# A change to a kernel

A Trainium2 kernel in raw Bass. Each change is traced through the code before it is run; then its result is given, and at the end why.

## The inputs

From the reference program:

~~~python
D_MODEL = 1024
BATCH = 1
SEQ = 512
DEPTH = 1
DEC_BATCH = 1
DEC_SEQ = 32
PAST_LEN = 128
CHUNK = 64
N_HEADS = D_MODEL // 128
HEAD_DIM = 64
V_DIM = 2 * HEAD_DIM
QK_WIDTH = N_HEADS * 2 * HEAD_DIM
V_WIDTH = N_HEADS * V_DIM
ROT_DIM = HEAD_DIM // 4
ROPE_THETA = 500000.0
ATTN_SCALE = HEAD_DIM ** -0.5
Q_BLOCK = 128
POOL_WINDOWS = (2, 4, 8, 16)
N_POOL_GROUPS = 4
POOL_WIDTH = D_MODEL // 2
POOL_GROUP_DIM = POOL_WIDTH // N_POOL_GROUPS
POOL_BUF = max(POOL_WINDOWS) - 1
N_EXPERT_GROUPS = 4
EXPERTS_PER_GROUP = 4
N_EXPERTS = N_EXPERT_GROUPS * EXPERTS_PER_GROUP
EXPERT_TOP_K = 2
EXPERT_HIDDEN = D_MODEL // 2
IN_WIDTH = POOL_WIDTH + 2 * QK_WIDTH + V_WIDTH + 2 * D_MODEL
IN_SPLITS = (POOL_WIDTH, POOL_WIDTH + QK_WIDTH, POOL_WIDTH + 2 * QK_WIDTH, POOL_WIDTH + 2 * QK_WIDTH + V_WIDTH)
RMS_EPS = 1e-6
kernel_name = 'hybrid_pool_diffattn_hiermoe_stream_step'
~~~

The reference program's inputs, by name, type and shape:

~~~text
x_prompt: float32 [1, 512, 1024]
x_sample: float32 [1, 32, 1024]
cache_k: float32 [1, 1, 128, 8, 128]
cache_v: float32 [1, 1, 128, 8, 128]
state_pool: float32 [1, 1, 15, 512]
norm_mix_g: float32 [1, 1024]
w_in: float32 [1, 1024, 5632]
b_gate: float32 [1, 2048]
lambda_q1: float32 [1, 64]
lambda_k1: float32 [1, 64]
lambda_q2: float32 [1, 64]
lambda_k2: float32 [1, 64]
subln_g: float32 [1, 128]
pool_w: float32 [1, 4, 128, 128]
pool_scale: float32 [1, 512]
w_pool_branch: float32 [1, 512, 1024]
w_attn_branch: float32 [1, 1024, 1024]
w_out: float32 [1, 1024, 1024]
norm_ffn_g: float32 [1, 1024]
w_router_group: float32 [1, 1024, 4]
b_router_group: float32 [1, 4]
w_router_expert: float32 [1, 4, 1024, 4]
b_router_expert: float32 [1, 4, 4]
w_expert_gate: float32 [1, 16, 1024, 512]
w_expert_up: float32 [1, 16, 1024, 512]
w_expert_down: float32 [1, 16, 512, 1024]
final_norm_g: float32 [1024]
~~~

## The kernel

This version passes the check below. Parts that the changes do not touch are left out, as marked.

~~~python
import math
from contextlib import ExitStack
import concourse.bass as bass
import numpy as np
from concourse import mybir
F32 = mybir.dt.float32
F32R = mybir.dt.float32r
I32 = mybir.dt.int32
ALU = mybir.AluOpType
ACT = mybir.ActivationFunctionType
AX = mybir.AxisListType
P = 128
D = 1024
KD = D // P
SEQ, DEC, PAST = 512, 32, 128
TOK = SEQ + DEC
HALF = TOK // 2
NT = 5
# ... lines 19 to 27 left out
EXPERTS, EG, EPG, HID = 16, 4, 4, 512
# ... lines 29 to 31 left out
TILES_PER_EXPERT = -(-TOK // P)
ROWS = TILES_PER_EXPERT * EXPERTS
TILE_COLS = TILES_PER_EXPERT + 1
TAIL = 2
NO_ROW = 1024
UP_BANKS = (1, 7)
UW = BUF + SEQ + BUF + DEC
US = BUF + SEQ + BUF
SLOT = 1024
RA, S, RM = 4, 4, 24
C_ID, C_COS, C_SIN, C_INV, C_TRI, C_ONE = 0, 128, 288, 448, 508, 636
C_IOTA, C_VAL, C_LIST, C_STEP, C_TILE, C_NONE, C_SLOT, C_W = (
    764, 780, 785, 795, 799, 805, 806, 934)
def constants():
# ... lines 46 to 48 left out
    pos[4] = np.concatenate([np.arange(SEQ - LAST, SEQ), PAST + np.arange(DEC)])
    inv = np.power(np.float32(THETA), -np.arange(0, ROT, 2, dtype=np.float32) / np.float32(ROT)).astype(np.float32)
    ang = (pos.astype(np.float32)[..., None] * inv).astype(np.float32)
    for col, f in ((C_COS, np.cos), (C_SIN, np.sin)):
        t = np.broadcast_to(f(ang)[:, :, None, :], (NT, P, 4, ROT // 2)).transpose(1, 0, 2, 3)
# ... lines 54 to 62 left out
    tok = np.arange(NT * P).reshape(NT, P).T.astype(np.float32)
    tok[:, 4] = np.arange(SEQ - LAST, TOK)
    tok, valid = tok[:, ORDER], valid[:, ORDER]
    for k in range(2):
        c[:, C_LIST + NT * k:C_LIST + NT * (k + 1)] = valid * (tok - NO_ROW)
    c[:, C_STEP:C_STEP + TILES_PER_EXPERT - 1] = P * np.arange(1, TILES_PER_EXPERT)
    c[:, C_TILE:C_TILE + TILE_COLS] = np.arange(TILE_COLS) % TILES_PER_EXPERT
# ... lines 70 to 72 left out
def build(nc, a, o):
    base0 = nc.sbuf_base
    base0 = (base0 + 63) // 64 * 64
    K = 1024
# ... lines 77 to 89 left out
    with ExitStack() as ctx:
        sem = lambda n: ctx.enter_context(nc.semaphore(n))
# ... lines 92 to 95 left out
        cst = small("cst", [P, C_W])
# ... lines 97 to 115 left out
        idi = small("idi", [P, ROWS + 2], I32)
# ... lines 117 to 123 left out
        keep = small("keep", [P, NT])
        kept = small("kept", [P, NT], I32)
        ids = small("ids", [P, 1], I32)
# ... lines 127 to 135 left out
        kh = hr("kh", [P, SEQ], F32R)
        kl = hr("kl", [P, SEQ], F32R)
# ... lines 138 to 166 left out
        xg = r3("xg", [P, 2, D])
        xh = r3("xh", [P, KD, P], F32R)
        xl = r3("xl", [P, KD, P], F32R)
        slot_hot = at("slot_hot", r3.pos[0], [P, 2, NT, P], F32R)
# ... lines 171 to 174 left out
        item_w = at("item_w", r3.pos[0], [P, 2, 2, NT, TILE_COLS * EXPERTS], F32R)
        yb = r3("yb", [P, 2, D])
        oht = r3("oht", [P, 2, NT, EXPERTS])
# ... lines 178 to 193 left out
        ra = [r5(f"ra{i}", [P, NT, EXPERTS]) for i in range(4)]
# ... lines 195 to 197 left out
        ge = r5("ge", [P, 2, NT, TILE_COLS])
        lw = r5("lw", [P, ROWS])
# ... lines 200 to 205 left out
        item_hot = at("item_hot", 195 * K, [P, 2, NT, TILE_COLS, EXPERTS], F32R)
# ... lines 207 to 218 left out
        ps = ctx.enter_context(nc.psum_tensor("ps", [P, 8, 512], F32))
# ... lines 220 to 238 left out
        ab_sum, ab_hi, ab_lo, o_mm, o_ev = (sem(n) for n in (
            "ab_sum", "ab_hi", "ab_lo", "o_mm", "o_ev"))
        gb_in, h2_done, h2_mm, h2_ev, lg_mm, gd_done, ge_done, sel_done, pos_mm, hot_done, ls_mm, id_done, xg_clear = (
            sem(n) for n in ("gain_in", "h2_done", "h2_mm", "h2_ev", "lg_mm", "gd_done", "ge_done",
                             "sel_done", "pos_mm", "hot_done", "list_mm", "id_done", "xg_clear"))
# ... lines 244 to 251 left out
        g_in = [sem(f"gather_in{i}") for i in range(2)]
        y_out = [sem(f"y_out{i}") for i in range(2)]
        Y0 = (3 * 16, 2 * 16)
        EXTRA = (ROWS - EXPERTS) // 2
# ... lines 256 to 260 left out
        ids_done, f_late = sem("ids_done"), sem("f_late")
        acc_in, wgt_done, lw_mm, lw_done = sem("acc_in"), sem("wgt_done"), sem("lw_mm"), sem("lw_done")
        y15_sum, rs15, y15_done = sem("last_sum"), sem("last_scale"), sem("last_done")
        g_ch, s_ch = sem("gather_copy"), sem("scatter_copy")
        id_m = cst[:, C_ID:C_ID + P]
# ... lines 266 to 278 left out
                job("pl", 1, [a["pool_w"][0].rearrange("g c e -> c g e")])
                jobs.insert(len(jobs) - 2, ("pl", 0, [len(ws) - 1]))
            if i == 3:
                jobs.append(("last", 0, []))
        for i in range(4):
            job("pA", i, [columns(a["w_pool_branch"][0], 256 * i, 0)])
        H0 = len(ws)
        GB0 = H0 + 4 * HEADS
        AB0 = GB0 + 8
        O0 = AB0 + 8
        NCH = O0 + 8
        LAST_ROWS, MAP = (next(j for j, (s, i, _) in enumerate(jobs) if (s, i) == v) for v in (("last", 0), ("pl", 1)))
        act_jobs = [j for j, (s, _, _) in enumerate(jobs) if s != "pA"]
        dve_jobs = [j for j, (s, _, _) in enumerate(jobs) if s in ("pl", "pA")]
        count = lambda js, j: sum(1 for v in js if v <= j)
        WH = 768
        GROUPS = ((0, 2), (1, 4), (3,))
        NGR = len(GROUPS)
        PLACE = {0: 384, 2: 0, 1: 0, 4: 256, 3: 0}
        def keys_at(t):
            return slice(PLACE[t], PLACE[t] + (P * (t + 1) if t < 4 else 2 * P))
        FINAL = (4, 0, 1, 2, 3)
        AT_BANKS = (4, 6, 4, 6, 4)
        TOKEN_PARTS = (slice(0, 2 * P), slice(2 * P, TOK))
        LAST_TILE = ORDER[-1]
        HALVES = (slice(0, HD), slice(HD, P))
# ... lines 305 to 311 stand in the diff
            return WH if n < GB0 else SLOT
        def later_source(n):
            if n < AB0:
                m, q = divmod(n - GB0, 2)
                return columns(w_in, GATE0 + D + 256 * m, 4 * q)
            if n < O0:
                m, q = divmod(n - AB0, 2)
                return columns(a["w_attn_branch"][0], 256 * m, 4 * q)
            m, q = divmod(n - O0, 4)
            return a["w_out"][0][2 * P * q:2 * P * (q + 1), 512 * m:512 * (m + 1)].rearrange("(k p) n -> p k n", p=P)
        def head_source(h, k):
            return w_in[P * k:P * (k + 1), Q0:Q0 + 3 * D].rearrange(
                "p (s h c) -> p s h c", s=3, h=HEADS)[:, :, h, :]
        def arrival(n):
            return raw_in[n % RA], 16 * sum(1 for m in range(n + 1) if m % RA == n % RA and not H0 <= m < GB0)
        def raw_view(n, src):
            d = rawA[:, n % RA, 0:words(n)]
            return d.rearrange("p (k n) -> p k n", k=src.shape[1])
        new_k, new_v = o["new_k_prompt"][0, 0], o["new_v_prompt"][0, 0]
        new_ks, new_vs = o["new_k_sample"][0, 0], o["new_v_sample"][0, 0]
        moe_src = (a["w_expert_gate"][0], a["w_expert_up"][0], a["w_expert_down"][0])
        def split_slot(n):
            if n < O0:
                return wh[:, n % S, :], wl[:, n % S, :]
            m, q = divmod(n - O0, 4)
            if q < 2:
# ... lines 338 to 342 left out
        def _(sp):
# ... lines 344 to 351 left out
            sp.dma_start(x[0:LAST, 4, :], xp[SEQ - LAST:SEQ]).then_inc(x_in[4], 16)
# ... lines 353 to 355 left out
            sp.dma_start(cst[:, P:C_W], a["cst"][:, P:C_W]).then_inc(cst_in, 16)
# ... lines 357 to 429 left out
                                 moe_src[1][e, 4 * P * q:4 * P * (q + 1), 256 * half:256 * (half + 1)].rearrange(
                                     "(k p) n -> p k n", p=P)).then_inc(m_raw[slot], 16)
                else:
                    sp.dma_start(d, moe_src[2][e, P * (c - 8):P * (c - 7), :]).then_inc(m_raw[slot], 16)
            for n in range(O0, NCH):
                load(n, later_source(n))
            sp.wait_ge(ab_lo, 6)
            early = [4] + list(range(9, RM - 2))
            for s in early:
                moe_load(s, s // 12, s % 12)
            sp.wait_ge(o_mm, NT)
            for s in range(4):
                moe_load(s, s // 12, s % 12)
            def start_sums(i):
                t = ORDER[i]
                sp.wait_ge(o_ev, NT + i + 1)
                dst, r = (acc_rows[t * P:(t + 1) * P], slice(0, P)) if t < 4 else (acc_rows[SEQ:TOK], slice(LAST, P))
                sp.dma_start(dst, x[r, t, :]).then_inc(acc_in, 16)
            for i in range(NT - 1):
                start_sums(i)
            sp.wait_ge(o_mm, 2 * NT)
            for s in range(4, 9):
                if s not in early:
                    moe_load(s, s // 12, s % 12)
            start_sums(NT - 1)
            sp.wait_ge(h2_done, NT)
# ... lines 456 to 464 stand in the diff
                moe_load(slot, e, c)
            with sp.Fori(0, EXPERTS // 2 - 1) as ip:
                for par in range(2):
                    for c in range(12):
                        next_load(12 * par + c, 2 * ip + 2 + par, c, 24 * ip + 24 + 12 * par + c)
            sp.wait_ge(id_done, 1)
            more = sp.value_load(over[0:1, 0:1], min_val=0, max_val=1)
            with sp.If(more > 0):
                with sp.Fori(0, (ROWS - EXPERTS) // 2) as eh:
                    first = sp.snap((2 * eh) % EXPERTS)
                    for par in range(2):
                        for c in range(12):
                            next_load(12 * par + c, first + par, c, 12 * EXPERTS + 24 * eh + 12 * par + c)
            pairs = sp.snap(more * EXTRA + EXPERTS // 2)
            sp.wait_ge(m_lo, 24 * pairs - 12)
            sp.wait_ge(y_out[0], 16 * pairs + Y0[0])
            sp.dma_start(fy[LAST:P, 4], acc_rows[SEQ:TOK]).then_inc(fy_in[4], 16)
            for t in range(4):
                sp.dma_start(fy[:, t], acc_rows[P * t:P * (t + 1)]).then_inc(fy_in[t], 16)
            for j, t in enumerate(FINAL[:2]):
                dst, r = (o["y_prompt"][0, t * P:(t + 1) * P], slice(0, P)) if t < 4 else (o["y_sample"][0], slice(LAST, P))
                sp.wait_ge(f_done, j + 1)
                sp.dma_start(dst, ob[r, t, :]).then_inc(f_out, 16)
            sp.wait_ge(f_out, 16 * 2)
            sp.wait_ge(f_late, 16 * 3)
            sp.wait_ge(kv_out, 64 * HEADS)
            sp.wait_ge(y_out[1], 16 * pairs + Y0[1] + 16)
        @block.gpsimd
        def _(pool):
            def gather(i, par, c=None):
                c = i if c is None else c
                pool.tensor_copy(idn[:, par:par + 1], idi[:, bass.ds(c, 1)]).then_inc(g_ch, 1)
                pool.wait_ge(g_ch, i - 1)
                pool.sem_inc(p_go, 1)
                fetch(par, idn[:, par:par + 1])
            def fetch(par, rows):
                pool.indirect_dma_start(xg[:, par, :], None, h2d[:, :], bass.IndirectOffsetOnAxis(ap=rows, axis=0),
                                        bounds_check=TOK - 1, oob_is_err=False).then_inc(g_in[par], 16)
            def scatter(i, ip, par, c=None):
                c = i if c is None else c
                pool.tensor_copy(ydn[:, par:par + 1], idi[:, bass.ds(c, 1)]).then_inc(s_ch, 1)
                pool.wait_ge(s_ch, i + 1)
                pool.sem_inc(p_go, 1)
                pool.wait_ge(y_ev, 2 * i + 3)
                pool.sem_inc(p_go, 1)
                pool.wait_ge(y_out[1 - par], 16 * ip + Y0[1 - par] + 16 * par)
                pool.sem_inc(p_go, 1)
                pool.indirect_dma_start(acc_rows[:, :], bass.IndirectOffsetOnAxis(ap=ydn[:, par:par + 1], axis=0),
# ... lines 513 to 526 stand in the diff
            pool.wait_ge(id_done, 1)
            for par in range(2):
                fetch(par, idi[:, par:par + 1])
# ... lines 530 to 535 stand in the diff
                    c = None if ahead is None else ahead + par
                    pool.wait_ge(xg_mm, i + 2)
                    pool.sem_inc(p_go, 1)
                    gather(i + 2, par, c)
                    scatter(i, ip, par)
            with pool.Fori(0, EXPERTS // 2 - 2) as ip:
                pair(ip)
            pair(EXPERTS // 2 - 2, pool.snap(more * -2 * EXTRA + ROWS - 2))
            with pool.If(more > 0):
                with pool.Fori(EXPERTS // 2 - 1, ROWS // 2 - 1) as ip:
                    pair(ip)
            ip = pool.snap(more * EXTRA + EXPERTS // 2 - 1)
            pool.wait_ge(xg_mm, 2 * ip + 2)
            pool.sem_inc(p_go, 1)
            scatter(2 * ip, ip, 0, ROWS - 2)
            pool.wait_ge(y_out[0], 16 * ip + Y0[0] + 16)
            pool.sem_inc(p_go, 1)
            pool.indirect_dma_start(xg[:, 0, :], None, acc_rows[:, :],
                                    bass.IndirectOffsetOnAxis(ap=idi[:, ROWS - 1:ROWS], axis=0),
                                    bounds_check=TOK - 1, oob_is_err=False).then_inc(g_in[0], 16)
            def late_rows(j):
                t = FINAL[j]
                pool.wait_ge(f_done, j + 1)
                pool.indirect_dma_start(o["y_prompt"][0], bass.IndirectOffsetOnAxis(ap=kept[:, ORDER.index(t):ORDER.index(t) + 1], axis=0),
                                        ob[:, t, :], None, bounds_check=SEQ - 1, oob_is_err=False).then_inc(f_late, 16)
            pool.wait_ge(ids_done, 1)
# ... lines 562 to 564 left out
            pool.indirect_dma_start(o["y_prompt"][0], bass.IndirectOffsetOnAxis(ap=idi[:, ROWS - 1:ROWS], axis=0),
                                    yb[:, 0, :], None, bounds_check=SEQ - 1, oob_is_err=False).then_inc(y_out[1], 16)
            pool.indirect_dma_start(o["y_sample"][0], bass.IndirectOffsetOnAxis(ap=ids[:], axis=0),
# ... lines 568 to 571 left out
        def _(act):
# ... lines 573 to 606 left out
            act.dma_start(cst[:, C_ID:C_ID + P], a["cst"][:, C_ID:C_ID + P]).then_inc(id_in, 16)
# ... lines 608 to 630 left out
            nc.scalar.activation(U[:, :, BUF + SEQ:US], ps[:, 6, :].rearrange("p (g n) -> p g n", g=4)[:, :, 0:BUF],
# ... lines 632 to 635 left out
            for j, (stage, i, chunks) in enumerate(jobs):
# ... lines 637 to 648 left out
                if stage == "u":
                    early, late = (ps[:, b + 2 * h:b + 2 * h + 2, :] for h in range(2))
                    n1 = SEQ - U_CUT
                    nc.scalar.activation(U[:, 2 * i:2 * i + 2, BUF:BUF + U_CUT], early[:, :, 0:U_CUT], ACT.Copy)
                    nc.scalar.activation(U[:, 2 * i:2 * i + 2, BUF + U_CUT:BUF + SEQ], late[:, :, 0:n1], ACT.Copy)
# ... lines 654 to 717 left out
            def attend(g, nxt, early=None, last=False):
# ... lines 719 to 726 left out
                nc.scalar.activation(qh[:, 0:SEQ], ps[:, 5, :], ACT.Copy)
                nc.scalar.activation(kh[:], ps[:, 6, :], ACT.Copy).then_inc(tr_hi, 1)
                act.wait_ge(tr_mm, 2 * g + 2)
                nc.scalar.activation(qh[:, SEQ:TOK], ps[:, 7, LAST:P], ACT.Copy)
# ... lines 731 to 835 left out
            nc.scalar.activation(decm_hi, mA[:, :, SEQ:TOK], ACT.Copy).then_inc(ab_hi, 1)
            split_to(NCH - 1)
            def m_hi_split(n, par, c, rnd, first=False):
                slot = 12 * par + c
                act.wait_ge(m_raw[slot], 16 * (rnd + 1))
                if first:
                    act.wait_ge(o_mm, NT if c < 2 else 2 * NT)
# ... lines 843 to 916 left out
            act.wait_ge(id_done, 1)
# ... lines 918 to 922 left out
            def finish(ip):
                item(ip, 0, ROWS - 2)
# ... lines 925 to 963 left out
            with act.Else():
                with act.Fori(EXPERTS // 2 - 1, ROWS // 2 - 1) as ip:
# ... lines 966 to 968 left out
                finish(ROWS // 2 - 1)
        @block.vector
        def _(dve):
            V = nc.vector
            links = [0]
            def link(ins, base=0):
                links[0] += 1
                ins.then_inc(dch, 1)
                dve.wait_ge(dch, base + links[0])
# ... lines 978 to 996 left out
            V.memset(idi[:, ROWS:ROWS + 2], 0)
# ... lines 998 to 1029 left out
            V.tensor_tensor(wr[:], wr[:], gk[:].unsqueeze(2).broadcast_to([P, KD, EG + EXPERTS]), ALU.mult)
            dve.wait_ge(lam_e, 1)
            V.scalar_tensor_tensor(out=nlam[:], in0=lame[:, 1:2], scalar=-LAM_INIT, in1=lame[:, 0:1],
                                   op0=ALU.add, op1=ALU.subtract).then_inc(lam_done, 1)
            def pool_steps():
                dve.wait_ge(ws_act, 2)
                dve.wait_ge(st_ev, 1)
                link(V.tensor_tensor(B1[:, :, 1:UW], U[:, :, 1:UW], U[:, :, 0:UW - 1], ALU.add))
                yield
                link(V.tensor_tensor(B2[:, :, 3:UW], B1[:, 1:4, 3:UW], B1[:, 1:4, 1:UW - 2], ALU.add))
                yield
                link(V.tensor_tensor(B1[:, 2:4, 7:UW], B2[:, 1:3, 7:UW], B2[:, 1:3, 3:UW - 4], ALU.add))
                yield
                link(V.tensor_tensor(B2[:, 2, 15:UW], B1[:, 3, 15:UW], B1[:, 3, 7:UW - 8], ALU.add))
                for g, w in enumerate(WINDOWS):
                    sums = B1[:, g, :] if g % 2 == 0 else B2[:, g - 1, :]
                    inv = cst[:, C_INV + BUF * g:C_INV + BUF * (g + 1)]
                    V.tensor_tensor(dd[:, g, 0:BUF], sums[:, BUF:2 * BUF], inv, ALU.mult)
                    V.scalar_tensor_tensor(out=dd[:, g, BUF:SEQ], in0=sums[:, 2 * BUF:BUF + SEQ], scalar=1.0 / w,
                                           in1=U[:, g, 2 * BUF:BUF + SEQ], op0=ALU.mult, op1=ALU.subtract)
                    link(V.scalar_tensor_tensor(out=dd[:, g, SEQ:TOK], in0=sums[:, US:UW], scalar=1.0 / w,
# ... lines 1051 to 1093 left out
            def clamp(g, part, lk):
# ... lines 1095 to 1097 left out
                lk(V.tensor_tensor(att[:, tiles, g, :], att[:, tiles, g, :], clamped[:, tiles, :], ALU.add))
                V.tensor_scalar(clamped[:, tiles, :], att[:, tiles, g, :], CLAMP, -CLAMP, ALU.min,
                                ALU.max).then_inc(cl_done, 1)
            def probs(g, i, lk):
# ... lines 1102 to 1106 left out
                for c, t in enumerate(GROUPS[i]):
                    a0, a1 = E[i % 2][:, 0, keys_at(t)], E[i % 2][:, 1, keys_at(t)]
                    ins = V.scalar_tensor_tensor(out=a0, in0=a1, scalar=ratio[:, i % 2, c:c + 1], in1=a0,
                                                 op0=ALU.mult, op1=ALU.add)
                ins.then_inc(am_done, 1)
            def largest(g, i, lk):
# ... lines 1113 to 1118 left out
                for m in range(2):
# ... lines 1120 to 1122 left out
                    V.scalar_tensor_tensor(out=nb[:, i % 2, m, 0:n], in0=mx[:, i % 2, m, 0:n], scalar=-SCALE,
                                           in1=shift[:, m:m + 1].broadcast_to([P, n]), op0=ALU.mult,
                                           op1=ALU.add).then_inc(nb_done, 1)
# ... lines 1126 to 1129 left out
            def join_sample(g):
                dve.wait_ge(acc_ev, NT * (g + 1))
                V.tensor_tensor(qkv[LAST:P, 4, :], ps[2 * DEC:LAST, 4, 0:384], qkv[LAST:P, 4, :],
                                ALU.add).then_inc(dec_done, 1)
            def rope(g, lk):
                v = qkv[:, :, 0:256].rearrange("p t (g d) -> p t g d", g=4)
                x1, x2 = v[:, :, :, 0:8], v[:, :, :, 8:16]
                cos = cst[:, C_COS:C_COS + 160].rearrange("p (t g d) -> p t g d", t=NT, g=4)
                sin = cst[:, C_SIN:C_SIN + 160].rearrange("p (t g d) -> p t g d", t=NT, g=4)
# ... lines 1139 to 1145 left out
                V.tensor_tensor(x2, tmp[2], tmp[3], ALU.add).then_inc(rope_done, 1)
            def attend(g, nxt, lk, last=False):
# ... lines 1148 to 1151 left out
                V.tensor_tensor(ql[:, 0:SEQ], ps[:, 5, :], qh[:, 0:SEQ].bitcast(F32), ALU.subtract)
                V.tensor_tensor(kl[:], ps[:, 6, :], kh[:].bitcast(F32), ALU.subtract).then_inc(tr_lo, 1)
                dve.wait_ge(tr_hi, 2 * g + 2)
                V.tensor_tensor(ql[:, SEQ:TOK], ps[:, 7, LAST:P], qh[:, SEQ:TOK].bitcast(F32), ALU.subtract)
# ... lines 1156 to 1209 left out
            V.tensor_scalar(fin[:], ssb[:], full, 2.0 ** -20, ALU.is_lt, ALU.mult)
            V.tensor_scalar(rsa[:], rsa[:], P * EPS * SQ_SCALE, None, ALU.add).then_inc(ms_done, 1)
# ... lines 1212 to 1214 left out
            def scaled(t):
                V.tensor_tensor(att[:, t], att[:, t], rsa[:, t, :].unsqueeze(2).broadcast_to([P, HEADS, P]),
# ... lines 1217 to 1234 left out
            for m in range(4):
# ... lines 1236 to 1250 left out
                V.tensor_tensor(mA[:, 2 * m:2 * m + 2, :], mA[:, 2 * m:2 * m + 2, :], gt[:], ALU.add).then_inc(ab_sum, 1)
# ... lines 1252 to 1254 left out
            for c in range(2):
                r = lambda v: v.rearrange("p (h n) -> p h n", h=2)
                link(V.tensor_tensor(r(gt[:, c, :]), ps[:, 4 + 2 * c:6 + 2 * c, 0:HALF], r(gate[:, 6 + c, :]), ALU.mult))
                V.tensor_tensor(mA[:, 6 + c, :], mA[:, 6 + c, :], gt[:, c, :], ALU.add).then_inc(ab_sum, 1)
# ... lines 1259 to 1263 left out
            V.tensor_copy(decm_lo, ml[:, :, SEQ:TOK].bitcast(F32)).then_inc(ab_lo, 1)
            split_to(NCH - 4)
            def add_half(s):
                m, i = divmod(s, NT)
                t, hs = ORDER[i], slice(512 * m, 512 * m + 512)
                dve.wait_ge(o_mm, s + 1)
                if t < 4:
                    V.tensor_tensor(x[:, t, hs], ps[:, s % 4, :], x[:, t, hs], ALU.add).then_inc(o_ev, 1)
                else:
                    link(V.tensor_tensor(x[LAST:P, t, hs], ps[2 * DEC:LAST, s % 4, :], x[LAST:P, t, hs], ALU.add))
                    V.tensor_tensor(x[LAST:P, t, hs], ps[LAST:P, s % 4, :], x[LAST:P, t, hs], ALU.add).then_inc(o_ev, 1)
# ... lines 1275 to 1286 left out
            def m_lo_split(c):
                dve.wait_ge(m_hi, c + 1)
                sl = (c + 1) % S
                V.tensor_tensor(wl[:, sl, :], rawM[:, c, :], wh[:, sl, :].bitcast(F32), ALU.subtract).then_inc(m_lo, 1)
            bc = lambda r, n: r.unsqueeze(2).broadcast_to([P, NT, n])
# ... lines 1292 to 1296 left out
            iota = cst[:, C_IOTA:C_IOTA + EXPERTS].unsqueeze(1).broadcast_to([P, NT, EXPERTS])
            link(V.tensor_tensor(order[:], iota, bc(cst[:, C_VAL:C_VAL + NT], EXPERTS), ALU.mult))
            dve.wait_ge(ach, 2 * NT)
            V.tensor_scalar(ssx[:, :, 0], ssx[:, :, 0], EPS, None, ALU.add).then_inc(eps_added, 1)
            dve.wait_ge(gb_in, 32)
            for i in range(NT):
                if i == NT - 1:
# ... lines 1304 to 1306 left out
                    link(V.tensor_tensor(early, raw(7)[:, 0:NT - 1, :], early, ALU.add))
                    link(V.tensor_tensor(early, early, bc(rsx[:], 20)[:, 0:NT - 1, :], ALU.mult))
                    V.tensor_tensor(early, early, rb[:].unsqueeze(1).broadcast_to([P, NT - 1, 20]), ALU.add)
# ... lines 1310 to 1315 left out
                if 2 <= i < 4:
                    m_lo_split(i - 2)
            row_scale(NT - 1)
            dve.wait_ge(lg_mm, 2 * NT)
            link(V.tensor_tensor(lg[:, NT - 1, :], raw(7)[:, NT - 1, :], lg[:, NT - 1, :], ALU.add))
            link(V.scalar_tensor_tensor(out=lg[:, NT - 1, :], in0=lg[:, NT - 1, :], scalar=rsx[:, NT - 1:NT], in1=rb[:],
                                        op0=ALU.mult, op1=ALU.add))
            gl, el = lg[:, :, 0:EG], lg[:, :, EG:20]
            def first_max(src, n, m, onehot, scratch):
                link(V.tensor_reduce(m, src, AX.X, ALU.max))
                link(V.tensor_tensor(scratch, src, bc(m, n), ALU.is_equal))
                link(V.tensor_tensor(scratch, scratch, order[:, :, 0:n], ALU.mult))
                link(V.tensor_reduce(rt[:, 15, :], scratch, AX.X, ALU.min))
                link(V.tensor_tensor(onehot, iota[:, :, 0:n], bc(rt[:, 15, :], n), ALU.is_equal))
            gmax, m1, m2 = rt[:, 0, :], rt[:, 1, :], rt[:, 2, :]
            first_max(gl, EG, gmax, ra[0][:, :, 0:EG], ra[1][:, :, 0:EG])
            link(V.tensor_scalar(ra[0][:, :, 0:EG], ra[0][:, :, 0:EG], -NEG, NEG, ALU.mult, ALU.add))
            link(V.tensor_tensor(ra[1][:].rearrange("p t (g e) -> p t g e", g=EG), el.rearrange("p t (g e) -> p t g e", g=EG),
                                 ra[0][:, :, 0:EG].unsqueeze(3).broadcast_to([P, NT, EG, EPG]), ALU.add))
            first_max(ra[1][:], EXPERTS, m1, chosen[:, 0], ra[3][:])
            link(V.scalar_tensor_tensor(out=ra[2][:], in0=chosen[:, 0], scalar=2 * NEG, in1=ra[1][:], op0=ALU.mult, op1=ALU.add))
            first_max(ra[2][:], EXPERTS, m2, chosen[:, 1], ra[3][:])
            V.tensor_tensor(ra[1][:], chosen[:, 0], chosen[:, 1], ALU.add).then_inc(sel_done, 1)
            kt = lambda r, n: r.unsqueeze(3).broadcast_to([P, 2, NT, n])
            row = lambda c, n: cst[:, c:c + n].unsqueeze(1).unsqueeze(1).broadcast_to([P, 2, NT, n])
            values = cst[:, C_LIST:C_LIST + 2 * NT].rearrange("p (k t) -> p k t", k=2)
            V.tensor_tensor(oht[:, :, :, TAIL:], chosen[:, :, :, :EXPERTS - TAIL], kt(values, EXPERTS - TAIL), ALU.mult)
            link(V.tensor_tensor(oht[:, :, :, :TAIL], chosen[:, :, :, EXPERTS - TAIL:], kt(values, TAIL), ALU.mult))
            normal_rows(NT - 1, scaled=True)
            dve.wait_ge(pos_mm, 1)
            pos = ps[:, 7, 0:NT * EXPERTS].rearrange("p (t e) -> p t e", t=NT).unsqueeze(1).broadcast_to([P, 2, NT, EXPERTS])
            link(V.tensor_tensor(chosen[:], chosen[:], pos, ALU.mult))
            link(V.tensor_reduce(pk[:], chosen[:], AX.X, ALU.add))
            link(V.tensor_tensor(ge[:, :, :, 0:4], kt(pk[:], 4), row(C_STEP, 4), ALU.is_ge))
# ... lines 1350 to 1358 stand in the diff
                ins.then_inc(hot_done, 1)
# ... lines 1360 to 1375 stand in the diff
            link(V.tensor_tensor(rt[:, 4, :], rt[:, 4, :], rt[:, 3, :], ALU.mult))
            link(V.reciprocal(rt[:, 4, :], rt[:, 4, :]))
            link(V.tensor_copy(wgt[:, :, 0], rt[:, 4, :]))
# ... lines 1379 to 1384 stand in the diff
                                                 in0=item_hot[:, k].bitcast(F32).rearrange("p t j e -> p t (j e)"),
# ... lines 1386 to 1394 stand in the diff
                def ahead(c):
                    if final and c >= 12:
                        return
                    slot = (12 * par + c) % RM
                    dve.wait_ge(m_hi, n0 + c + 1)
                    sl = (c + 1) % S
                    V.tensor_tensor(wl[:, sl, :], rawM[:, slot, :], wh[:, sl, :].bitcast(F32),
                                    ALU.subtract).then_inc(m_lo, 1)
                for c in range(3, 7):
                    ahead(c)
                def hidden(half):
                    hs = slice(256 * half, 256 * half + 256)
                    if half == 0:
                        dve.wait_ge(si_done, i + 1)
                    dve.wait_ge(m_mm, n0 + 2 * half + 7)
                    V.tensor_tensor(hid[:, hs], ps[:, UP_BANKS[half], 0:256], hsl[:, hs], ALU.mult).then_inc(hid_done, 1)
                def hidden_lo(half):
                    hs = slice(256 * half, 256 * half + 256)
                    kk = slice(2 * half, 2 * half + 2)
                    dve.wait_ge(hid_hi, 2 * i + half + 1)
                    V.tensor_tensor(hl[:, kk, :], ps[:, 4, hs].rearrange("p (k n) -> p k n", k=2),
                                    hh[:, kk, :].bitcast(F32), ALU.subtract).then_inc(hid_lo, 1)
                ahead(7)
                hidden(0)
                ahead(8)
                hidden_lo(0)
                ahead(9)
                hidden(1)
                ahead(10)
                if final:
                    ahead(11)
                    hidden_lo(1)
                    return
                hidden_lo(1)
                ahead(11)
                ahead(12)
                rows(i + 1)
                for c in (13, 14):
                    ahead(c)
            def rows(i):
                dve.wait_ge(xg_hi, i + 2)
# ... lines 1436 to 1448 stand in the diff
            more = dve.value_load(over[0:1, 0:1], min_val=0, max_val=1)
            with dve.Fori(0, EXPERTS // 2 - 1) as ip:
                for par in range(2):
                    item(ip, par)
            def finish(ip):
                item(ip, 0)
                item(ip, 1, final=True)
                turned = {}
                def turn_root(j, v):
                    dve.wait_ge(f_rt, j)
                    links[0] += 1
                    V.reciprocal(v, v).then_inc(dch, 1)
                    turned[j] = links[0]
                def final_turn(j):
                    t = FINAL[j]
                    turn_root(ROOTS[j], rsx[0 if t < 4 else LAST:P, t:t + 1])
                def final_rows(j):
                    t = FINAL[j]
                    r = slice(0 if t < 4 else LAST, P)
                    dve.wait_ge(dch, turned[ROOTS[j]])
                    V.scalar_tensor_tensor(out=ob[r, t, :], in0=fy[r, t, :], scalar=rsx[r, t:t + 1], in1=gb[r],
                                           op0=ALU.mult, op1=ALU.mult).then_inc(f_done, 1)
                dve.wait_ge(gb_in, 48)
                final_turn(0)
                final_rows(0)
                dve.wait_ge(g_in[0], 16 * ip + 32)
                for b in range(2):
                    hs = slice(512 * b, 512 * b + 512)
                    dve.wait_ge(m_mm, 24 * ip + 24 + b)
                    V.scalar_tensor_tensor(out=yb[:, 1, hs], in0=ps[:, 5 + b, :], scalar=lw[:, ROWS - 1:ROWS], in1=xg[:, 0, hs],
                                           op0=ALU.mult, op1=ALU.add).then_inc(y15_sum, 1)
# ... lines 1480 to 1483 left out
                V.tensor_scalar(sum15[:, 0:1], sum15[:, 0:1], 1.0 / D, EPS, ALU.mult, ALU.add).then_inc(rs15, 1)
# ... lines 1485 to 1497 left out
            with dve.Else():
                with dve.Fori(EXPERTS // 2 - 1, ROWS // 2 - 1) as ip:
# ... lines 1500 to 1502 left out
                finish(ROWS // 2 - 1)
        @block.tensor
        def _(pe):
            T = nc.tensor
            def three(out, sh, sl, mh_, ml_, start, stop, **kw):
                T.matmul(out, sh, mh_, start=start, stop=False, **kw)
                T.matmul(out, sh, ml_, start=False, stop=False, **kw)
                return T.matmul(out, sl, mh_, start=False, stop=stop, **kw)
            def turn_rows(t):
# ... lines 1512 to 1514 left out
                for k in range(KD):
                    ins = T.transpose(ps[:, X_BANKS[t] + k // 4, P * (k % 4):P * (k % 4 + 1)],
# ... lines 1517 to 1545 left out
            def first_columns():
                for h in range(2):
# ... lines 1548 to 1552 left out
                    if h == 0:
# ... lines 1554 to 1556 left out
                        for g in range(NG):
                            ins = T.transpose(ps[:, 6, P * g:P * g + BUF], stt[0:BUF, P * g:P * g + P],
                                              cst[0:BUF, C_ID:C_ID + BUF])
                        ins.then_inc(st_mm, 1)
            for j, (stage, i, chunks) in enumerate(jobs):
# ... lines 1562 to 1582 left out
                elif stage == "last":
                    for k, c1 in enumerate((BUF + SEQ, UW)):
                        for g in range(NG):
                            ins = T.transpose(ps[:, b + k, P * g:P * g + P], U[:, g, c1 - P:c1], id_m)
# ... lines 1587 to 1598 left out
            def project_first():
                def tile(j, t):
# ... lines 1601 to 1605 left out
                    T.matmul(ps[:, t, 0:384], both, wh[:, sl, wc], start=j == 0, stop=False)
                    return T.matmul(ps[:, t, 0:384], both, wl[:, sl, wc], start=False, stop=False)
# ... lines 1608 to 1620 left out
            def project(h, j, after={}):
# ... lines 1622 to 1626 left out
                for t in range(NT):
# ... lines 1628 to 1634 left out
                    else:
                        both = dec[:, 2 * DEC * j:2 * DEC * j + P]
                        T.matmul(ps[:, t, 0:384], both, wh[:, sl, wc], start=j == 0, stop=False)
                        ins = T.matmul(ps[:, t, 0:384], both, wl[:, sl, wc], start=False, stop=j == KD - 1)
# ... lines 1639 to 1644 left out
            def turn(g):
# ... lines 1646 to 1648 left out
                for m in range(2):
                    for t in range(4):
                        ins = T.transpose(ps[:, 5 + m, P * t:P * t + P], qkv[:, t, P * m:P * m + P], id_m)
# ... lines 1652 to 1654 left out
                for m in range(2):
                    T.transpose(ps[:, 7, P * m:P * m + P], qkv[:, 4, P * m:P * m + P], id_m)
                pe.wait_ge(ckv_in, 32 * (g + 1))
                T.transpose(ps[:, 7, 2 * P:3 * P], ckv[:, 0, :], id_m).then_inc(tr_mm, 1)
            def scores(g, i):
# ... lines 1660 to 1664 left out
                for t in GROUPS[i]:
                    for low_q, low_k in ((False, False), (True, False), (False, True)):
                        for m, r in enumerate(HALVES):
                            keys = (kl if low_k else kh)[r, 0:P * (t + 1)] if t < 4 else (ktl if low_k else kth)[r, :]
                            ins = T.matmul(ps[:, 5 + m, keys_at(t)], (ql if low_q else qh)[r, col(t)], keys,
                                           start=not (low_q or low_k), stop=low_k)
                ins.then_inc(sc_mm, 1)
            def turn_probs(g, i):
# ... lines 1673 to 1675 left out
                for k in range(4):
                    ins = T.transpose(ps[:, 7, P * k:P * k + P], E[i % 2][:, 0, P * k:P * k + P], id_m)
                ins.then_inc(ta_mm, 1)
            def values(g, i):
                pe.wait_ge(atl_done, NGR * g + i + 1)
                for c, t in enumerate(GROUPS[i]):
                    vs = range(t + 1) if t < 4 else (4, NT)
                    k0, o0 = PLACE[t] // P, 2 * P * c
                    for kb, v in enumerate(vs):
                        T.matmul(ps[:, 7, o0:o0 + 2 * P], ath[:, k0 + kb, :], vv[:, v], start=kb == 0, stop=False)
                        ins = T.matmul(ps[:, 7, o0:o0 + P], atl[:, k0 + kb, :], vv[:, v, 0, :], start=False, stop=kb == len(vs) - 1)
# ... lines 1687 to 1737 left out
            def turn_attention(t):
# ... lines 1739 to 1747 left out
                for k in range(KD):
                    ins = T.transpose(ps[:, AT_BANKS[t] + k // 4, P * (k % 4):P * (k % 4 + 1)], att[:, t, k, :], id_m)
# ... lines 1750 to 1796 left out
            def turn_half(s):
# ... lines 1798 to 1802 left out
                for k in range(4):
                    ins = T.transpose(ps[:, 4 + s % 2, P * k:P * k + P], x[:, t, 512 * m + P * k:512 * m + P * k + P], id_m)
                ins.then_inc(h2_mm, 1)
            def logits_half(s):
                m, i = divmod(s, NT)
                pe.wait_ge(h2_ev, s + 1)
                for k in range(4):
                    ins = T.matmul(ps[:, 6 + m, 20 * i:20 * i + 20], h2T[:, 4 * (s % 2) + k, :], wr[:, 4 * m + k, :],
                                   start=k == 0, stop=k == 3)
                ins.then_inc(lg_mm, 1)
            def idle_products(n, bank, one, many):
                for _ in range(n):
                    T.matmul(ps[:, bank, :], one, many, start=True, stop=True)
            chunk = (wh[:, 0, 0:P], wl[:, 0, 0:512])
            slots = (slot_hot[:, 1, 0, :], slot_hot[:, 0, 0:4, :].rearrange("p t n -> p (t n)"))
            for s in range(2 * NT):
# ... lines 1819 to 1824 left out
                for q in range(4):
# ... lines 1826 to 1831 left out
                    for j in (2 * q, 2 * q + 1):
# ... lines 1833 to 1837 left out
                        else:
                            both = decm[:, 2 * DEC * j:2 * DEC * j + P]
                            T.matmul(bank, both, h[:, wc], start=j == 0, stop=False)
                            ins = T.matmul(bank, both, l[:, wc], start=False, stop=j == KD - 1)
                    if q == 1 and s:
                        turn_half(s - 1)
                    if q == 2 and s == 2 * NT - 1:
                        logits_half(s - 1)
                ins.then_inc(o_mm, 1)
                if 0 < s < 2 * NT - 1:
                    logits_half(s - 1)
            idle_products(IDLE[0], 2, *chunk)
            turn_half(2 * NT - 1)
            idle_products(IDLE[1], 2, *chunk)
            logits_half(2 * NT - 1)
            idle_products(IDLE[2], 2, *chunk)
            pe.wait_ge(sel_done, 1)
            ones, tri = cst[:, C_ONE:C_ONE + P], cst[:, C_TRI:C_TRI + P]
            picked = ra[1][:].rearrange("p t e -> p (t e)")
            T.matmul(ps[:, 7, 0:NT * EXPERTS], tri, picked, start=True, stop=False, skip_group_check=True)
            for d in range(1, NT):
                ins = T.matmul(ps[:, 7, d * EXPERTS:NT * EXPERTS], ones, picked[:, 0:(NT - d) * EXPERTS], start=False,
                               stop=d == NT - 1, skip_group_check=True)
            ins.then_inc(pos_mm, 1)
            for t in range(NT):
                ins = T.matmul(ps[:, 6, 128:128 + EXPERTS], ones, ra[1][:, t, :], start=t == 0, stop=t == NT - 1)
            ins.then_inc(cum_done, 1)
            idle_products(IDLE[3], 2, *chunk)
# ... lines 1866 to 1876 stand in the diff
                    for b in range(2):
                        for k in range(4 * b, 4 * b + 4):
                            ins = T.transpose(ps[:, 2 + b, P * (k % 4):P * (k % 4 + 1)], xg[:, par, P * k:P * k + P], id_m)
                        ins.then_inc(xg_mm, 1)
                    return
                pe.wait_ge(xg_lo, 2 * i)
                for k in range(KD):
                    ins = T.transpose(ps[:, 2 + k // 4, P * (k % 4):P * (k % 4 + 1)], xg[:, par, P * k:P * k + P], id_m)
                ins.then_inc(xg_mm, 1)
            def item(ip, par, final=False):
                i = 2 * ip + par
                n0 = 24 * ip + 12 * par
                def up(c):
                    pe.wait_ge(m_lo, n0 + c + 1)
                    rows, width = (2, 512) if c < 4 else (4, 256)
                    bank = 0 if c < 4 else UP_BANKS[(c - 4) // 2]
                    for kk in range(rows):
                        k = rows * (c % 4 if c < 4 else c % 2) + kk
                        wc = slice(width * kk, width * kk + width)
                        ins = three(ps[:, bank, 0:width], xh[:, k, :], xl[:, k, :], wh[:, (c + 1) % S, wc],
                                    wl[:, (c + 1) % S, wc], k == 0, k == KD - 1)
                    ins.then_inc(m_mm, 1)
                def turn_hidden(half):
                    pe.wait_ge(hid_done, 2 * i + half + 2)
                    for k in range(2 * half, 2 * half + 2):
                        ins = T.transpose(ps[:, 4, P * k:P * k + P], hid[:, P * k:P * k + P], id_m)
# ... lines 1903 to 1933 left out
            pe.wait_ge(id_done, 1)
# ... lines 1935 to 1937 left out
            parts = ps[:, 4, ROWS:3 * ROWS].rearrange("p (a n) -> p a n", a=2)
            for k in range(2):
                for t in range(NT):
                    ins = T.matmul(parts, slot_hot[:, k, t, :], item_w[:, :, k, t, TAIL:TAIL + ROWS],
                                   start=(k == t == 0), stop=(k == 1 and t == NT - 1))
            ins.then_inc(lw_mm, 1)
            idle_products(IDLE[5], 7, *slots)
# ... lines 1945 to 1952 left out
            with pe.Else():
                with pe.Fori(EXPERTS // 2 - 1, ROWS // 2 - 1) as ip:
                    for par in range(2):
                        item(ip, par)
                finish(ROWS // 2 - 1)
# ... lines 1958 to 1961 left out
_OUTS = [("y_prompt", (1, SEQ, D)), ("y_sample", (1, DEC, D)),
         ("new_k_prompt", (1, 1, SEQ, HEADS, P)), ("new_v_prompt", (1, 1, SEQ, HEADS, P)),
# ... lines 1964 to 1966 left out
def kernel(**inputs):
# ... lines 1968 to 1974 left out
    for name in _INS + ["cst"]:
# ... lines 1976 to 1982 left out
~~~

## The check

Each version is built for the chip and then run in the instruction-level simulator with its race detector on. The run must end, and the outputs must be finite and agree with the reference within bounds. A version can fail by a data race, a semaphore race, a deadlock, NaN or inf, wrong values, a read of memory that it has not written, or a refusal by the build. The simulator fills memory that was never written with NaN and refuses most reads of bytes that still belong to an earlier tile. The race detector takes semaphore waits and drains, with what follows from them, as order. Queue order serves between TensorE's matmuls and transposes, except in the row-tile case below; on another engine it does not order a compute instruction's write after an earlier compute instruction's read, whatever the distance. It also counts as data races, when nothing orders them, two engines on one PSUM bank and 32-partition quadrant, reads included; two matmuls from different row tiles of one tiling mode into one bank and quadrant; and two Pool instructions in which different Q7 cores both read or both write the same 16 partitions, the cores being counted from each operand's start partition. A wait on an engine's compute instruction covers its earlier compute instructions. Most reads of SBUF or PSUM bytes last written under another tensor's name are refused, padding included.

## Change 1, to the kernel above

~~~diff
--- before.py
+++ after.py
@@ -305,7 +305,8 @@
         X_BANKS, FIRST_SPLITS = (4, 0, 6, 2, 4), (-1, 0, 1, 2, 3)
         U_CUT = 2 * P
         U_HALVES = (slice(0, U_CUT), slice(U_CUT, TOK))
-        IDLE = (3, 2, 24, 6, 24, 0)
+        IDLE = (3, 2, 24, 8, 5, 0, 9)
+        FIRST = EXPERTS - TAIL
         def words(n):
             if n < H0:
                 return 512 if n == jobs[MAP][2][0] else SLOT
@@ -456,9 +457,9 @@
             sp.dma_start(gb[:], a["final_norm_g"].partition_broadcast(P)).then_inc(gb_in, 16)
             for par in range(2):
                 sp.wait_ge(y_out[par], Y0[par])
+            sp.wait_ge(g_in[0], 16)
             for s in (RM - 2, RM - 1):
                 moe_load(s, 1, s % 12)
-            sp.wait_ge(g_in[0], 16)
             def next_load(slot, e, c, n):
                 sp.wait_ge(m_lo, n - RM + 1)
                 sp.sem_inc(sp_go, 1)
@@ -513,14 +514,14 @@
                                         yb[:, par, :], None, bounds_check=TOK - 1, oob_is_err=False,
                                         compute_op=ALU.add).then_inc(y_out[par], 16)
             for i, t in enumerate(ORDER):
+                if i == NT - 1:
+                    pool.wait_ge(o_mm, 2 * NT)
+                    pool.memset(xg[:], 0.0).then_inc(xg_clear, 1)
                 pool.wait_ge(h2_done, i + 1)
                 if t < 4:
                     pool.dma_start(h2d[t * P:(t + 1) * P], hb[:, i % 2, :]).then_inc(y_out[i % 2], 16)
                 else:
                     pool.dma_start(h2d[SEQ:TOK], hb[LAST:P, i % 2, :]).then_inc(y_out[i % 2], 16)
-            pool.wait_ge(o_mm, 2 * NT)
-            pool.wait_ge(sel_done, 1)
-            pool.memset(xg[:], 0.0).then_inc(xg_clear, 1)
             pool.wait_ge(xg_clear, 1)
             for par in range(2):
                 pool.wait_ge(y_out[par], Y0[par])
@@ -530,6 +531,7 @@
             pool.wait_ge(acc_in, 16 * NT)
             pool.wait_ge(id_done, 1)
             more = pool.value_load(over[0:1, 0:1], min_val=0, max_val=1)
+            pool.wait_ge(id_done, 2)
             def pair(ip, ahead=None):
                 for par in range(2):
                     i = 2 * ip + par
@@ -1350,9 +1352,7 @@
             link(V.tensor_reduce(pj[:], ge[:, :, :, 0:4], AX.X, ALU.add))
             link(V.scalar_tensor_tensor(out=pk[:], in0=pj[:], scalar=float(-P), in1=pk[:], op0=ALU.mult, op1=ALU.add))
             link(V.tensor_tensor(ge[:], kt(pj[:], TILE_COLS), row(C_TILE, TILE_COLS), ALU.is_equal))
-            for k in range(2):
-                V.tensor_tensor(item_hot[:, k], ge[:, k].unsqueeze(3).broadcast_to([P, NT, TILE_COLS, EXPERTS]),
-                                oht[:, k].unsqueeze(2).broadcast_to([P, NT, TILE_COLS, EXPERTS]), ALU.mult)
+            V.tensor_tensor(item_hot[:, :, :, 0, :], kt(ge[:, :, :, 0], EXPERTS), oht[:], ALU.mult)
             for k in range(2):
                 ins = V.tensor_tensor(slot_hot[:, k], pk[:, k].unsqueeze(2).broadcast_to([P, NT, P]),
                                       cst[:, C_SLOT:C_SLOT + P].unsqueeze(1).broadcast_to([P, NT, P]), ALU.is_equal)
@@ -1360,16 +1360,15 @@
             dve.wait_ge(cum_done, 1)
             link(V.tensor_reduce(rt[:, 7, 0:1], ps[:, 6, 128:128 + EXPERTS], AX.X, ALU.max))
             V.tensor_scalar(over[:], rt[:, 7, 0:1], float(P), None, ALU.is_gt)
-            place = ps[:, 7, 0:NT * EXPERTS].rearrange("p (t e) -> p t e", t=NT)[:, :, EXPERTS - 1]
-            link(V.scalar_tensor_tensor(out=keep[:], in0=place, scalar=float(P), in1=ra[1][:, :, EXPERTS - 1],
-                                        op0=ALU.is_lt, op1=ALU.mult))
-            link(V.scalar_tensor_tensor(out=keep[:], in0=keep[:], scalar=float(4 * NO_ROW),
-                                        in1=cst[:, C_LIST:C_LIST + NT], op0=ALU.mult, op1=ALU.add))
-            V.tensor_scalar(kept[:], keep[:], float(NO_ROW), None, ALU.add)
             V.tensor_tensor(rt[:, 8:12, :].rearrange("p g t -> p t g"), gl, bc(gmax, EG), ALU.subtract)
             V.tensor_tensor(rt[:, 12, :], m2, m1, ALU.subtract).then_inc(gd_done, 1)
             dve.wait_ge(ls_mm, 1)
-            V.tensor_scalar(idi[:, 0:ROWS], ps[:, 4, 0:ROWS], float(NO_ROW), None, ALU.add).then_inc(id_done, 1)
+            V.tensor_scalar(idi[:, 0:FIRST], ps[:, 5, 0:FIRST], float(NO_ROW), None, ALU.add).then_inc(id_done, 1)
+            for k in range(2):
+                ins = V.tensor_tensor(item_hot[:, k, :, 1:, :],
+                                      ge[:, k, :, 1:].unsqueeze(3).broadcast_to([P, NT, TILE_COLS - 1, EXPERTS]),
+                                      oht[:, k].unsqueeze(2).broadcast_to([P, NT, TILE_COLS - 1, EXPERTS]), ALU.mult)
+            ins.then_inc(hot_done, 1)
             dve.wait_ge(ge_done, 1)
             link(V.tensor_reduce(rt[:, 3, :], rt[:, 8:12, :].rearrange("p g t -> p t g"), AX.X, ALU.add))
             link(V.tensor_scalar(rt[:, 4, :], rt[:, 12, :], 1.0, None, ALU.add))
@@ -1379,6 +1378,7 @@
             link(V.tensor_tensor(wgt[:, :, 1], rt[:, 4, :], rt[:, 12, :], ALU.mult))
             link(V.tensor_copy(wgh[:], wgt[:]))
             link(V.tensor_tensor(wgl[:], wgt[:], wgh[:].bitcast(F32), ALU.subtract))
+            dve.wait_ge(hot_done, 3)
             for part, w in ((0, wgh[:].bitcast(F32)), (1, wgl[:])):
                 for k in range(2):
                     ins = V.scalar_tensor_tensor(out=item_w[:, part, k], scalar=-0.5,
@@ -1386,9 +1386,18 @@
                                                  in1=w[:, :, k].unsqueeze(2).broadcast_to([P, NT, TILE_COLS * EXPERTS]),
                                                  op0=ALU.is_lt, op1=ALU.mult)
             ins.then_inc(wgt_done, 1)
-            dve.wait_ge(id_done, 1)
-            link(V.tensor_scalar(ids[:], idi[:, ROWS - 1:ROWS], -float(SEQ), 2.0, ALU.add, ALU.mult))
-            V.tensor_scalar(ids[:], ids[:], 1, None, ALU.logical_shift_right).then_inc(ids_done, 1)
+            dve.wait_ge(ls_mm, 2)
+            V.tensor_scalar(idi[:, FIRST:ROWS], ps[:, 5, FIRST:ROWS], float(NO_ROW), None, ALU.add).then_inc(id_done, 1)
+            def tail_lists():
+                place = ps[:, 7, 0:NT * EXPERTS].rearrange("p (t e) -> p t e", t=NT)[:, :, EXPERTS - 1]
+                link(V.scalar_tensor_tensor(out=keep[:], in0=place, scalar=float(P), in1=ra[1][:, :, EXPERTS - 1],
+                                            op0=ALU.is_lt, op1=ALU.mult))
+                link(V.scalar_tensor_tensor(out=keep[:], in0=keep[:], scalar=float(4 * NO_ROW),
+                                            in1=cst[:, C_LIST:C_LIST + NT], op0=ALU.mult, op1=ALU.add))
+                V.tensor_scalar(kept[:], keep[:], float(NO_ROW), None, ALU.add)
+                dve.wait_ge(id_done, 2)
+                link(V.tensor_scalar(ids[:], idi[:, ROWS - 1:ROWS], -float(SEQ), 2.0, ALU.add, ALU.mult))
+                V.tensor_scalar(ids[:], ids[:], 1, None, ALU.logical_shift_right).then_inc(ids_done, 1)
             def item(ip, par, final=False):
                 i = 2 * ip + par
                 n0 = 24 * ip + 12 * par
@@ -1436,13 +1445,14 @@
                 V.tensor_tensor(xl[:].rearrange("p (b k) n -> p b k n", b=2),
                                 ps[:, 2:4, :].rearrange("p b (k n) -> p b k n", k=4),
                                 xh[:].bitcast(F32).rearrange("p (b k) n -> p b k n", b=2), ALU.subtract).then_inc(xg_lo, 2)
-            m_lo_split(2)
             dve.sem_inc(hid_done, 1)
             for b in range(2):
                 dve.wait_ge(xg_hi, b + 1)
                 ks = slice(4 * b, 4 * b + 4)
                 V.tensor_tensor(xl[:, ks, :], ps[:, 2 + b, :].rearrange("p (k n) -> p k n", k=4), xh[:, ks, :].bitcast(F32),
                                 ALU.subtract).then_inc(xg_lo, 1)
+            m_lo_split(2)
+            tail_lists()
             dve.wait_ge(lw_mm, 1)
             link(V.tensor_copy(lw[:], ps[:, 4, ROWS:2 * ROWS]))
             V.tensor_tensor(lw[:], ps[:, 4, 2 * ROWS:3 * ROWS], lw[:], ALU.add).then_inc(lw_done, 1)
@@ -1866,11 +1876,19 @@
             for k in range(2):
                 pe.wait_ge(hot_done, k + 1)
                 for t in range(NT):
-                    ins = T.matmul(ps[:, 4, 0:ROWS], slot_hot[:, k, t, :],
-                                   item_hot[:, k, t].rearrange("p j e -> p (j e)")[:, TAIL:TAIL + ROWS],
+                    ins = T.matmul(ps[:, 5, 0:FIRST], slot_hot[:, k, t, :], item_hot[:, k, t, 0, TAIL:],
                                    start=(k == t == 0), stop=(k == 1 and t == NT - 1))
             ins.then_inc(ls_mm, 1)
             idle_products(IDLE[4], 2, *slots)
+            pe.wait_ge(hot_done, 3)
+            pe.wait_ge(id_done, 1)
+            for k in range(2):
+                for t in range(NT):
+                    ins = T.matmul(ps[:, 5, FIRST:ROWS], slot_hot[:, k, t, :],
+                                   item_hot[:, k, t].rearrange("p j e -> p (j e)")[:, EXPERTS:TAIL + ROWS],
+                                   start=(k == t == 0), stop=(k == 1 and t == NT - 1))
+            ins.then_inc(ls_mm, 1)
+            idle_products(IDLE[6], 2, *slots)
             def gathered(ip, par, i):
                 pe.wait_ge(g_in[par], 16 * (ip + 1))
                 if isinstance(i, int) and i == 0:
~~~

### Trace

1. Hunks, in order.
- `IDLE` gains a seventh entry; new `FIRST` = 16 − 2 = 14.
- SP: `wait_ge(g_in[0], 16)` moves ahead of the `moe_load` of slots 22, 23.
- Pool: `memset(xg)` moves ahead of the last `h2d` store; the `sel_done` wait goes.
- Pool: new `wait_ge(id_done, 2)`.
- DVE: `item_hot` is first written for j = 0 only.
- DVE: the `keep` block leaves; `idi[:, 0:14]` is read from bank 5; `item_hot` j = 1..5 raises `hot_done` to 3.
- DVE: new `wait_ge(hot_done, 3)` before `item_w`.
- DVE: `idi[:, 14:80]` after `ls_mm` 2, `id_done` to 2; `tail_lists` defined.
- DVE: `m_lo_split(2)` moves after the `xl` loop; `tail_lists()` follows it.
- PE: the list matmul splits into two groups in bank 5; `ls_mm` reaches 2; `IDLE[6]` products on bank 2.

2. Shapes. TOK = 544, TILES_PER_EXPERT = 5, ROWS = 80, TILE_COLS = 6. The old operand was flat columns 2:82 of `(j e)`. The new first part `[:, k, t, 0, 2:]` is flat 2:16 (14 columns, output 0:14); the second is 16:82 (66 columns, output 14:80). Coverage is the same and both widths are even. The j = 0 write has a [P, 2, 5, 16] output, three free dims, matching `kt(ge[:, :, :, 0], 16)` and `oht[:]`. The later write is [P, 5, 5, 16] per k. Nothing illegal is seen in these operands.

3. SP move. `g_in[0]` 16 needs `fetch(0, ...)`, which needs `xg_clear`, `y_out` and `id_done` 1. None of these waits on slots 22 and 23. The loads only start later, so no cycle forms.

4. Early `memset(xg)`. It waits only on `o_mm` 10. Did `sel_done` guard bytes under `xg` still in use? `sel_done` follows `lg_mm` 10, hence the `h2T` reads of `logits_half(9)` and the `wh`/`wl` reads of `IDLE[0]`, `IDLE[1]`, all issued after `o_mm` 10. The placement of `r3` and `h2T` is left out, so this stays open as a possible race.

5. Semaphore counts. `hot_done`: 1 and 2 from `slot_hot`, 3 from the new loop, all DVE. `ls_mm`: two PE increments. `id_done`: two DVE increments, the second behind `ls_mm` 2, and PE raises that only after `pe.wait_ge(id_done, 1)`, so 1 always comes from the first. Cycle check: DVE raises `hot_done` 3 without a further wait after `ls_mm` 1; PE then raises `ls_mm` 2; DVE raises `id_done` 2; Pool has already issued both first fetches at `id_done` 1. All waits can be met.

6. `item_hot` ordering. PE's first group reads j = 0 after `hot_done` 1, a later DVE instruction, which covers the write. The j ≥ 1 writes touch other bytes than that group reads, and come after `ls_mm` 1. The second group waits `hot_done` 3; DVE's own read for `item_w` waits the same value. Closed.

7. Bank 5. The first group's prior users are `turn_half(9)` (bank 4 + 1), whose evacuation is covered through `h2_ev` 10 in `logits_half(9)`. DVE reads 0:14 after `ls_mm` 1. The second group writes the bank after `id_done` 1, so that read has completed. Its `start` clears bits only, and columns 0:14 are already consumed. DVE reads 14:80 after `ls_mm` 2. The next write of bank 5 is the down projection of item 0, behind `m_lo` increments that DVE issues after that read, such as `m_lo_split(2)`. Ordered.

8. `idi`. First fetches read columns 0, 1 after `id_done` 1; the write to 14:80 is disjoint. `gather(2)` onward follow `id_done` 2. `ids` reads column 79 after `dve.wait_ge(id_done, 2)`. `over` is written before the first `id_done` increment, so the `value_load` waits at 1 still cover it.

9. `item_w` address. `item_w` sits at `r3.pos[0]` just before `yb`, so it starts on `yb` and is 2·2·5·96·4 = 7680 bytes, inside `yb`'s 8192. `oht` lies beyond; the later read of `oht` meets no overwrite from it.

10. The moved `keep` block. `place` reads `ps[:, 7, 0:80]`, all 128 partitions, the positions from the `pos_mm` group. Before the change this read preceded the `id_done` increment on DVE, and PE ran `pe.wait_ge(id_done, 1)` before the `lw` matmuls, so every later PE write of bank 7 was behind it. Now it runs after the `xl` loop and `m_lo_split(2)`. Which PE writes of bank 7 follow? `idle_products(IDLE[5], 7, ...)` has count 0 and emits nothing. The next is `up(c)` with `UP_BANKS[(c - 4) // 2]`: c = 4, 5 use bank 1; c = 6, 7 use bank 7.

11. Item 0, n0 = 0. `up(6)` waits `m_lo` ≥ 7. `m_lo` reaches 1, 2 from `m_lo_split(0)`, `(1)`, and 3 from `m_lo_split(2)`. Values 4 to 7 come from `ahead(3)`..`ahead(6)` in DVE's `item(0, 0)`, after `tail_lists()` in program order. A wait on an engine's compute instruction covers its earlier compute instructions, and the `place` read is also `link`ed. So bank 7 still holds the positions when read, provided the omitted PE lines 1935 to 1937 and 1945 to 1952 write nothing there; those lines are left out. While `place` is read, PE may run `up(0)`..`up(2)` in bank 0, a different bank. ScalarE's first reads of banks 2, 3 for `xh` are complete by then, since the `xl` loop has waited for `xg_hi` 2.

12. Other inputs of `tail_lists`. `ra[1]` is read later than before. It is an `r5` tensor, as are `ge` and `lw`; what else overlays that region (for example slots 22, 23 of `rawM` or `hid`) is left out. `ge` is likewise read later, just after the `id_done` 1 increment. SP's loads of slots 22, 23 wait `g_in[0]` 16, which orders them only after `id_done` 1. If those slots overlay `ge` or `ra[1]` there is a race; previously these loads waited only for `y_out`, behind `h2_done` 5 from `normal_rows`, which precedes the `ge` writes, so they could not overlay `ge`. `ra[1]` was also read after that point. That closes the slot case. `links` counts are static and `tail_lists` runs outside the loops, so `dch` values stay consistent. `kept` is covered by `ids_done`.

13. `IDLE[6]` products on bank 2. They precede the `gathered` transposes into bank 2 in TensorE queue order, and ScalarE and DVE read the bank only after `xg_mm`. `slot_hot` overlays the region starting after `xl`; its readers there are unchanged in kind, and `lw` matmuls still follow.

14. `m_lo_split(2)` later. It needs `m_hi` 3, as before; PE's `up(2)` needs it after `xg_lo`. `xg_lo` no longer waits on it, which removes a dependency. A VectorE read of bank 5 against `xg` transposes in banks 2, 3 is no conflict.

15. Weighing. No printed line shows a fault. The riskiest visible access is the late read of bank 7, closed by `pe.wait_ge(m_lo, n0 + c + 1)` at c = 6. The bank 5 reuse is closed by `pe.wait_ge(id_done, 1)`. The open risk is the memset without `sel_done`, whose overlay is not printed; a failure there would be a data race. The forecast is a pass.

Verdict before the run: it passes the check (chance of passing: 66 in 100).

### Result

The version passed the check. It also gave the right result on a Trainium2 chip.

## Why change 1 passed

A near version failed with a data race:

~~~text
PsumBankConflict: PSUM bank conflict (core 0): PE WRITE(ps) and the earlier DVE READ(ps) both use PSUM bank 4, partitions 0-31, and nothing orders them: the earlier instruction is DVE instruction #661 and engine PE is only synchronized with DVE instructions through #660.
Prior Instruction I-3551 : DVE TensorScalarPtr wait:S[list_mm]>=2 out=[dt.int32@idi_72_set+14:[[82, 128], [1, 66]]] in=[dt.float32@ps_set+2062:[[4096, 128], [1, 66]], 1024] op0=AluOpType.add reverse0=False op1=AluOpType.bypass reverse1=False apply_transpose=False is_tensor_scalar_addr=False is_scalar_tensor_tensor=False is_tensor_tensor_scan=False negate_second_output=False  update:S[id_done]++1
[cut]
~~~

From that version to this one:

~~~diff
--- before.py
+++ after.py
@@ -1388,5 +1388,5 @@
             ins.then_inc(wgt_done, 1)
             dve.wait_ge(ls_mm, 2)
-            V.tensor_scalar(idi[:, FIRST:ROWS], ps[:, 4, FIRST:ROWS], float(NO_ROW), None, ALU.add).then_inc(id_done, 1)
+            V.tensor_scalar(idi[:, FIRST:ROWS], ps[:, 5, FIRST:ROWS], float(NO_ROW), None, ALU.add).then_inc(id_done, 1)
             def tail_lists():
                 place = ps[:, 7, 0:NT * EXPERTS].rearrange("p (t e) -> p t e", t=NT)[:, :, EXPERTS - 1]
@@ -1882,7 +1882,8 @@
             idle_products(IDLE[4], 2, *slots)
             pe.wait_ge(hot_done, 3)
+            pe.wait_ge(id_done, 1)
             for k in range(2):
                 for t in range(NT):
-                    ins = T.matmul(ps[:, 4, FIRST:ROWS], slot_hot[:, k, t, :],
+                    ins = T.matmul(ps[:, 5, FIRST:ROWS], slot_hot[:, k, t, :],
                                    item_hot[:, k, t].rearrange("p j e -> p (j e)")[:, EXPERTS:TAIL + ROWS],
                                    start=(k == t == 0), stop=(k == 1 and t == NT - 1))
~~~

The easiest place to break was the PSUM bank of the split list matmul. VectorE's second read, `idi[:, FIRST:ROWS]` behind `dve.wait_ge(ls_mm, 2)`, raises `id_done` to 2, but the printed TensorE lines wait only for `id_done` 1.

In the near version that read was in bank 4: I-3551 reads 66 columns at `ps_set+2062`, which is 4 × 512 + 14. The message reports a later TensorE write to bank 4, with TensorE synchronized only through DVE #660. The printed part, which is cut, does not name the write. It is likely the `parts` matmuls into `ps[:, 4, ROWS:3 * ROWS]`; #660 is likely the instruction raising `wgt_done`. The columns are disjoint, but the check counts two engines on one bank and quadrant as a race. The Trainium skill's page "PSUM — Partial Sum Buffer" likewise states that other addresses in the same bank and quadrant still collide. Before the change the single bank 4 read raised `id_done` 1, which TensorE awaited ahead of `parts`.

This version reads bank 5, whose next TensorE use is, as far as the printed lines show, item 0's down projection, which the trace puts behind `m_lo` increments issued after that read; its own lines are left out, and the clean run agrees. Since both groups now share bank 5, `pe.wait_ge(id_done, 1)` holds the second group until VectorE has read columns 0:14; removing it was not run.

The trace in hindsight. Step 7 decided it: it ordered both bank 5 reads, by `pe.wait_ge(id_done, 1)` and by `m_lo`. It did not note that bank 4 would have met the `parts` matmuls. Step 4's doubt about the `memset` without `sel_done` is settled for the check by the clean race-detector run, as is step 11's proviso on omitted bank 7 writes. Step 7's down-projection wait, step 11's ScalarE banks and step 12's overlay argument rested on left-out lines.

To carry over. When a matmul result is split so that VectorE reads PSUM a second time under a higher semaphore count, find TensorE's next write to that bank, at any columns, and check that one of its waits covers the second read.
